# A change to a kernel

A Trainium2 kernel in Tile for eight cores. Each change is traced through the code before it is run; then its result is given, and at the end why.

## The inputs

From the reference program:

~~~python
D_MODEL = 1024
BATCH = 1
SEQ = 256
DEPTH = 2
GRID_W = 64
CTX_LEN = 256
MIX_WIDTH = 2 * D_MODEL
SSD_WIDTH = D_MODEL
SSD_HEAD_DIM = 64
SSD_HEADS = SSD_WIDTH // SSD_HEAD_DIM
SSD_GROUPS = 2
SSD_HPG = SSD_HEADS // SSD_GROUPS
SSD_STATE = 128
SSD_CHUNK = 128
CONV_K = 3
CONV_CH = SSD_WIDTH + 2 * SSD_GROUPS * SSD_STATE
GLA_HEADS = 4
GLA_V_WIDTH = MIX_WIDTH - SSD_WIDTH
GLA_K_WIDTH = GLA_V_WIDTH // 2
GLA_DK = GLA_K_WIDTH // GLA_HEADS
GLA_DV = GLA_V_WIDTH // GLA_HEADS
GLA_GATE_RANK = 16
GLA_GATE_NORM = 16.0
GLA_CHUNK = 64
D_FF = 4 * D_MODEL
EPS = 1e-6
IN_COLS = (2 * SSD_WIDTH + 2 * SSD_GROUPS * SSD_STATE + 2 * SSD_HEADS
           + 2 * GLA_K_WIDTH + 2 * GLA_V_WIDTH + 2 * GLA_GATE_RANK)
kernel_name = 'hybrid_ssd_gla_prefix_dit_block'
_drawn_inputs = setup_float32
def setup_float32(seed: int = 0) -> dict:
    key = jax.random.key(0)
    ks = jax.random.split(key, 24)
    D = D_MODEL
    f32 = jnp.float32
    def nrm(k, shape, scale):
        return jax.random.normal(k, shape, f32) * scale
    dt0 = jnp.exp(jax.random.uniform(ks[10], (DEPTH, 2, SSD_HEADS), f32)
                  * (math.log(0.1) - math.log(0.001)) + math.log(0.001))
    return {
        'x': nrm(ks[0], (BATCH, SEQ, D), 1.0),
        'c': nrm(ks[1], (BATCH, D), 1.0),
        'ctx': nrm(ks[2], (BATCH, CTX_LEN, D), 1.0),
        'c_ctx': nrm(ks[3], (D,), 1.0),
        'w_ada': nrm(ks[4], (DEPTH, D, 6 * D), 0.5 * D ** -0.5),
        'b_ada': nrm(ks[5], (DEPTH, 6 * D), 0.02),
        'norm1_g': 1.0 + nrm(ks[6], (DEPTH, D), 0.02),
        'w_in': nrm(ks[7], (DEPTH, D, IN_COLS), D ** -0.5),
        'conv_w': nrm(ks[8], (DEPTH, CONV_K, CONV_K, CONV_CH), 1.0 / CONV_K),
        'conv_b': nrm(ks[9], (DEPTH, CONV_CH), 0.02),
        'dt_bias': dt0 + jnp.log(-jnp.expm1(-dt0)),
        'a_log': jnp.log(jax.random.uniform(ks[11], (DEPTH, 2, SSD_HEADS), f32, minval=1.0, maxval=16.0)),
        'd_skip': 1.0 + nrm(ks[12], (DEPTH, 2, SSD_HEADS), 0.02),
        'ssd_norm_g': 1.0 + nrm(ks[13], (DEPTH, SSD_WIDTH), 0.02),
        'gla_w2': nrm(ks[14], (DEPTH, 2, GLA_GATE_RANK, GLA_K_WIDTH), GLA_GATE_RANK ** -0.5),
        'gla_b2': nrm(ks[15], (DEPTH, 2, GLA_K_WIDTH), 0.02),
        'gla_norm_g': 1.0 + nrm(ks[16], (DEPTH, GLA_DV), 0.02),
        'w_out': nrm(ks[17], (DEPTH, MIX_WIDTH, D), MIX_WIDTH ** -0.5),
        'norm2_g': 1.0 + nrm(ks[18], (DEPTH, D), 0.02),
        'w_ff1': nrm(ks[19], (DEPTH, D, D_FF), D ** -0.5),
        'w_ff2': nrm(ks[20], (DEPTH, D_FF, D), D_FF ** -0.5),
        'final_norm_g': 1.0 + nrm(ks[21], (D,), 0.02),
    }
def setup_float32(seed=0):
    import zlib
    import numpy as np
    out = dict(_drawn_inputs(seed))
    spreads = {}
    factors = {'norm1_g': 4.978,
     'conv_b': 26.261,
     'd_skip': 200.0,
     'ssd_norm_g': 52.018,
     'gla_b2': 8.0,
     'gla_norm_g': 26.95,
     'norm2_g': 12.348,
     'final_norm_g': 20.732}
    for name, (base, spread) in spreads.items():
        noise = np.random.default_rng([zlib.crc32(name.encode()), seed]).standard_normal(out[name].shape)
        drawn = base * np.exp(spread * noise) if base else spread * noise
        out[name] = __import__('jax').numpy.asarray(drawn.astype(out[name].dtype))
    for name, factor in factors.items():
        out[name] = (out[name] * factor).astype(out[name].dtype)
    return out
def setup_inputs():
    return {k: jnp.asarray(v).astype(jnp.bfloat16) for k, v in setup_float32(0).items()}
~~~

## The kernel

This version passes the check below. Parts that the changes do not touch are left out, as marked.

~~~python
import numpy as np
import ml_dtypes
from concourse import mybir
import concourse.bass as bass
BF = mybir.dt.bfloat16
F32 = mybir.dt.float32
U8 = mybir.dt.uint8
AF = mybir.ActivationFunctionType
OP = mybir.AluOpType
AX = mybir.AxisListType
G8 = [list(range(8))]
EPS = 1e-6
CORES = ("core_a", "core_b", "hbm")
def input_shard_spec():
    return {
        "x": (None, CORES, None),
        "ctx": (None, CORES, None),
        "c": (None, CORES),
        "c_ctx": (CORES,),
        "w_ada": (None, CORES, None),
        "dt_bias": (None, None, CORES),
        "a_log": (None, None, CORES),
# ... lines 23 to 43 left out
    sq = [(kc == mc) & (kj <= mi), (kc == mc) & (kj >= mi), kc == mc, (kc == 0) & (mc >= 0), (kc == 1) & (mc >= 0)]
# ... lines 45 to 52 left out
class Eng:
    def __init__(self, eng, key, strict, pin):
        self.eng, self.key, self.strict, self.pin, self.last = eng, key, strict, pin, None
    def __getattr__(self, name):
        f = getattr(self.eng, name)
        def call(*a, **k):
            i = f(*a, **k)
            if self.key in self.strict and self.last is not None:
                self.pin(i, self.last, "written order")
            self.last = i
            return i
        return call
def bc(ap, axis, n):
    a = ap.unsqueeze(axis)
    s = list(a.shape)
    s[axis] = n
    return a.broadcast_to(s)
def kernel(tc, ins, outs):
    nc = tc.nc
    P_ = nc.gpsimd
    out = outs[0]
    NOSYNC = mybir.DependencyInfo(mybir.DependencyClass.NoSync, mybir.DependencyReason.DATA)
    def after(a, b, why):
        tc.add_manual_dep(a.ins, b.ins.name, NOSYNC, reason=why)
    strict = set()
    V, S_, T_ = Eng(nc.vector, "V", strict, after), Eng(nc.scalar, "S", strict, after), Eng(nc.tensor, "T", strict, after)
    Y_ = Eng(nc.sync, "Y", strict, after)
    last_mm = {}
    def mm(t, o, lhsT, rhs, start, stop):
        i = T_.matmul(o, lhsT, rhs, start=start, stop=stop, skip_group_check=True)
        if id(t) in last_mm:
            after(i, last_mm[id(t)][0], "bank order")
        last_mm[id(t)] = (i, t)
        return i
# ... lines 87 to 90 left out
    with tc.sbuf_pool(name="per", bufs=1) as per, tc.sbuf_pool(name="wk", bufs=2) as wk, \
            tc.psum_pool(name="ps", bufs=1) as pp:
        def PT(shape, dt, name):
            return per.tile(shape, dt, name=name, tag=name)
        cur = {"s": 0}
        OWN = ("raw", "xbc", "qd", "em", "ug", "pay", "rec", "Hb", "Sb")
        def WT(shape, dt, name):
            nb = int(np.prod(shape[1:])) * (4 if dt == F32 else 2)
            if name.startswith(OWN):
                return wk.tile(shape, dt, name=name, tag=name, bufs=1)
            if nb <= 512:
                return wk.tile(shape, dt, name=name, tag=name, bufs=2)
            tag, b = ("k1", 6) if nb <= 1024 else ("k2", 4) if nb <= 2048 else ("k4", 2)
            tag += str(cur["s"])
            return wk.tile(shape, dt, name=name, tag=tag, bufs=b)
        def PS(name, dt=F32, small=False, shape=(128, 512), s=None):
            if "alt" in cur:
                cur["alt"] = s = 1 - cur["alt"]
            tag, b = ("ps0", 4) if small or (cur["s"] if s is None else s) == 0 else ("ps1", 4)
            return pp.tile(list(shape), dt, name=name, tag=tag, bufs=b)
        pid = nc.sync.partition_id()
        SYNC = mybir.DependencyInfo(mybir.DependencyClass.Sync, mybir.DependencyReason.DATA)
        pace = {"n": 0, "prev": []}
        def paced(i):
            if pace["n"]:
                if len(pace["prev"]) >= pace["n"]:
                    hold(i, pace["prev"][-pace["n"]])
                pace["prev"].append(i)
            return i
        def hold(i, prev):
            tc.add_manual_dep(i.ins, prev.ins.name, SYNC, reason="paced load")
# ... lines 122 to 151 left out
        def load_ada(l, part):
            lo, hi, tg = (0, 2048, "wadaA") if part == 0 else (2048, 6144, "wadaB")
            wada[l, part] = PT([128, hi - lo], BF, tg)
            st = 1024 if l else 2048
            for c0 in range(lo, hi, st):
                i = paced(Y_.dma_start(out=wada[l, part][:, c0 - lo:c0 - lo + st], in_=ins["w_ada"][l, :, c0:c0 + st]))
                lastload.append(i)
# ... lines 159 to 170 left out
        def small_loads():
            Y_.dma_start(out=cB[:], in_=d_cb[:, :])
            for h in range(2):
                Y_.dma_start(out=pb[64 * h:64 * h + 64, :, :],
                                  in_=ins["d_skip"][:, :, h].unsqueeze(0).broadcast_to([64, 2, 2]),
                                  allow_slow_non_contiguous=True)
            Y_.dma_start(out=cM[:], in_=d_mg[:, :])
# ... lines 178 to 180 left out
        SEC = {"z": 0, "xs": 1024, "B": 2048, "C": 2304, "q": 2592, "k": 3104, "v": 3616, "r": 4640}
        IDX = {n: i for i, n in enumerate(("xs", "B", "C", "z", "r", "k", "q", "v"))}
        win, wdt, wga = [], [], []
        def win_alloc(l):
            win.append([PT([128, 8, 128], BF, f"win{n}") for n in IDX])
            wdt.append(PT([128, 8, 2, 2], BF, "wdt"))
            wga.append(PT([128, 8, 32], BF, "wga"))
        def load_win(l, names, held=None):
            src = ins["w_in"][l, :, :].rearrange("(k p) n -> p k n", p=128)
            for n in names:
                if n == "dt":
                    for d in range(2):
                        j = paced(Y_.dma_start(out=wdt[l][:, :, d, :], in_=src[:, :, bass.ds(pid * 2 + 2560 + 16 * d, 2)],
                                              allow_slow_non_contiguous=True))
                        if held:
                            hold(j, held)
# ... lines 197 to 213 left out
        def load_wout(l, part=(0, 1), held=None):
            if len(wout) == l:
                wout.append([PT([128, 8, 1024], BF, f"wout{j}") for j in range(2)])
            for j in part:
                for q in range(8):
                    i = paced(Y_.dma_start(out=wout[l][j][:, q, :], in_=ins["w_out"][l, j * 1024 + q * 128:j * 1024 + (q + 1) * 128, :]))
                    if held:
                        hold(i, held)
        def load_f1(l, held=None):
            wf1.append(PT([128, 8, 512], BF, "wf1"))
            for q in range(4):
                i = paced(Y_.dma_start(out=wf1[l][:, 2 * q:2 * q + 2, :],
                                      in_=ins["w_ff1"][l, q * 256:(q + 1) * 256, :].rearrange("(k p) n -> p k n", p=128)))
                if held:
                    hold(i, held)
        def load_f2(l, held=None):
            wf2.append(PT([128, 4, 1024], BF, "wf2"))
            for q in range(4):
                i = paced(Y_.dma_start(out=wf2[l][:, q, :], in_=ins["w_ff2"][l, q * 128:(q + 1) * 128, :]))
                if held:
                    hold(i, held)
# ... lines 235 to 239 left out
        load_win(0, ("dt", "ga"))
        def allgather(dst, src, pat, stream, sizes=None):
            with tc.collective(replica_groups=G8, shared_outs=[dst[:]], sems=1, stream=stream) as cc:
                (rs,) = cc.sems
                inc = cc.remote_dma_broadcast_einops(dst[:], src[:], remote_sem=rs, repeat=pat, sizes=sizes)
                cc.wait_inc(rs, inc, acquire=[dst[:]])
        def alltoall(pairs, stream):
            with tc.collective(replica_groups=G8, shared_outs=[d for d, _ in pairs], sems=1, stream=stream) as cc:
                (rs,) = cc.sems
                inc = 0
                for d, sr in pairs:
                    inc += cc.remote_dma_broadcast_einops(d, sr, remote_sem=rs, rearrange="R p S f -> S p R f")
                cc.wait_inc(rs, inc, acquire=[d for d, _ in pairs])
        def allgather2(dsts, srcs, pat, stream, sizes):
            with tc.collective(replica_groups=G8, shared_outs=[d[:] for d in dsts], sems=2, stream=stream) as cc:
                incs = [cc.remote_dma_broadcast_einops(d[:], sr, remote_sem=rs, repeat=pat, sizes=sizes)
                        for d, sr, rs in zip(dsts, srcs, cc.sems)]
                for d, rs, inc in zip(dsts, cc.sems, incs):
                    cc.wait_inc(rs, inc, acquire=[d[:]])
        def alltoall2(dsts, srcs, stream):
            with tc.collective(replica_groups=G8, shared_outs=[d[:] for d in dsts], sems=2, stream=stream) as cc:
                incs = [cc.remote_dma_broadcast_einops(d[:], sr[:], remote_sem=rs, rearrange="R p S f -> S p R f")
                        for d, sr, rs in zip(dsts, srcs, cc.sems)]
                for d, rs, inc in zip(dsts, cc.sems, incs):
                    cc.wait_inc(rs, inc, acquire=[d[:]])
        def transp(rows, n, name, dt=F32):
            ps = PS("psT", BF, shape=(128, 128))
            T_.transpose(ps[:, 0:n], rows[0:n, :], ident[0:n, 0:n])
            t = PT([128, n], dt, name)
            V.tensor_copy(out=t[:], in_=ps[:, 0:n])
            return t
        omean = []
        for i in range(4):
            if i in (0, 2, 3):
                o_ = PT([128, 128], BF, "om%d" % i)
                V.memset(o_[:], (1.0 / 1024, 0, 1.0 / 512, 1.0 / 256)[i])
                omean.append(o_[:])
            else:
                omean.append(None)
        epsd = PT([128, 1], F32, "epsd")
        V.memset(epsd[:], EPS)
# ... lines 281 to 284 left out
        SETN = {"silu": "silu_and_others", "sp": "softplus", "le": "natural_log_exp_and_others"}
        KIND = {AF.Silu: "silu", AF.Softplus: "sp", AF.Exp: "le", AF.Ln: "le"}
        tab = {"kind": None, "load": None, "ops": []}
        def TA(out, in_, func, **kw):
            kind = KIND[func]
            if tab["kind"] != kind:
                ld = nc.scalar.preload_act_table_set(SETN[kind])
                for f in tab["ops"]:
                    after(ld, f, "act table phase")
                if tab["load"] is not None:
                    after(ld, tab["load"], "act table phase")
                tab.update(kind=kind, load=ld, ops=[])
            i = S_.activation(out=out, in_=in_, func=func, **kw)
            after(i, tab["load"], "act table phase")
            tab["ops"].append(i)
            return i
        wsrc = PT([128, 512], BF, "wsrc")
        V.memset(wsrc[:], 0.0)
        def warm(n):
            ps = PS("warm")
            for _ in range(n):
                T_.matmul(ps[:], wsrc[:, 0:128], wsrc[:], start=True, stop=True, skip_group_check=True)
        strict.add("T")
        warm(8)
        cs = PT([128, 2], BF, "cs")
        cmx = PT([128, 2], F32, "cmx")
        V.tensor_scalar(out=cmx[:], in0=csr[:], scalar1=-80.0, scalar2=None, op0=OP.max)
        cex = PT([128, 2], F32, "cex")
        TA(out=cex[:], in_=cmx[:], func=AF.Exp, scale=-1.0)
# ... lines 314 to 317 left out
        V.tensor_tensor(out=cs[:], in0=csr[:], in1=csg[:], op=OP.mult)
        def ada_mm(ps, off, l, part, behind=None):
            n = 16 if part == 0 else 32
            for t in range(n):
                i = mm(ps, ps[:, off + 2 * t:off + 2 * t + 2], wada[l, part][:, t * 128:(t + 1) * 128], cs[:], True, True)
                if behind is not None and t == 0:
                    after(i, behind, "fill")
        psa0 = PS("psada", small=True)
        def ada_first():
            ada_mm(psa0, 0, 0, 0)
        xsq = WT([64, 1024], BF, "xsq")
        xss = PT([64, 1], F32, "xss")
        V.scalar_tensor_tensor(out=xsq[:], in0=xt[:], scalar=1.0, in1=xt[:], op0=OP.mult, op1=OP.mult, accum_out=xss[:])
# ... lines 331 to 339 left out
        V.tensor_scalar(out=xh[:], in0=xt[:], scalar1=xrs[:], scalar2=None, op0=OP.mult)
# ... lines 341 to 349 left out
        def ug_gather(s):
            ug = WT([128, 8, 256], BF, "ug%d" % s)
            allgather(ug, us[s][0], "R p (k t) -> S p k (R t)", s, dict(k=8))
            ugn.append(ug)
# ... lines 354 to 358 left out
        hres = [PT([128, 8, 32], F32, f"h{s}") for s in range(2)]
# ... lines 360 to 375 left out
            def fin(l, part, off, stage=None):
                c0, c1 = (0, 2) if part == 0 else (2, 6)
                w = (c1 - c0) * 16
                if stage in (None, 0):
                    V.tensor_reduce(out=sm[:, off:off + w], in_=g[:, :, off:off + w].rearrange("p r f -> p f r"), axis=AX.X, op=OP.add)
                if stage == 0:
                    return
                V.tensor_tensor(out=mod[l][:, c0:c1, :, :], in0=sm[:, off:off + w].rearrange("p (c k s) -> p c k s", c=c1 - c0, s=2),
                                in1=bc(p1[:, l * 48 + c0 * 8:l * 48 + c1 * 8].rearrange("p (c k) -> p c k", k=8), 3, 2), op=OP.add)
            return fin
        gsc = {}
        def mkG(l, which):
            base = 96 + 16 * which + 8 * l
            ch = 1 if which == 0 else 4
            t = PT([128, 8, 2], F32, f"G{l}{which}")
            t1 = PT([128, 8, 2], F32, f"Gt{l}{which}")
            V.tensor_scalar(out=t1[:], in0=mod[l][:, ch, :, :], scalar1=1.0, scalar2=None, op0=OP.add)
            V.tensor_tensor(out=t[:], in0=t1[:], in1=bc(p1[:, base:base + 8], 2, 2), op=OP.mult)
            gsc[l, which] = t
# ... lines 395 to 426 left out
        def mk_dskd(l):
            dskd[l] = PT([128, 128], BF, "dskd%d" % l)
            V.tensor_scalar(out=dskd[l][:], in0=ident, scalar1=dsum[:, l:l + 1], scalar2=None, op0=OP.mult)
# ... lines 430 to 432 left out
        V.tensor_scalar(out=nb2[:], in0=p2[:, 34:38], scalar1=-1.0, scalar2=None, op0=OP.mult)
# ... lines 434 to 439 left out
        def rms_sq(s, eng="S"):
            cur["s"] = s
            sq = WT([128, 8, 32], BF, "nsq")
            if eng == "S":
                S_.activation(out=sq[:], in_=hres[s][:], func=AF.Square)
            else:
                V.tensor_tensor(out=sq[:], in0=hres[s][:], in1=hres[s][:], op=OP.mult)
            return sq
        def rms_rs(sq):
            ps = PS("psn")
            for k in range(8):
                mm(ps, ps[:, 0:32], omean[0], sq[:, k, :], k == 0, k == 7)
            ln = WT([128, 32], F32, "nln")
            TA(out=ln[:], in_=ps[:, 0:32], func=AF.Ln, bias=epsd[:])
            rs = WT([128, 32], F32, "nrs")
            TA(out=rs[:], in_=ln[:], func=AF.Exp, scale=-0.5)
            return rs
        def norm_hg(s, l, which, eng="S"):
            cur["s"] = s
            if eng == "V":
                sq = rms_sq(s, eng)
            hg = WT([128, 8, 32], F32, "nhg")
            V.tensor_tensor(out=hg[:], in0=hres[s][:], in1=bc(gsc[l, which][:, :, 1 - s], 2, 32), op=OP.mult)
            return sq if eng == "V" else rms_sq(s), hg
        def norm_mod(s, l, which, sqhg, warmup=0, split=False):
            cur["s"] = s
            si = 1 - s
# ... lines 467 to 481 left out
        def kview(ug, k):
            return ug[k // 4][:, k % 4, :] if isinstance(ug, list) else ug[:, k, :]
        def steps(gen, n=100):
            s0 = cur["s"]
            for _ in range(n):
                if next(gen, "end") == "end":
                    break
            cur["s"] = s0
        TAPS = {0: [4, 3, 5], 1: [4, 0, 1, 2, 3, 5, 6, 7, 8]}
        def proj(l, ug, name, ps, off, ks=range(8)):
            o = ps[:, off:off + 256]
            for k in ks:
                mm(ps, o, win[l][IDX[name]][:, k, :], kview(ug, k), k == 0, k == 7)
        class Conv:
            def __init__(a, l, s, ug):
                a.l, a.s, a.ug = l, s, ug
                a.raw = WT([128, 3, 256], BF, "raw%d" % s)
                a.act = WT([128, 3, 256], BF, "xbc%d" % s)
                a.cv = {}
            def proj(a, n, eng, later=False):
                cur["s"] = a.s
                t = IDX[n]
                ps = PS("psraw")
                proj(a.l, a.ug, n, ps, 0)
                copy = lambda: (S_.copy if eng == "S" else V.tensor_copy)(out=a.raw[:, t, :], in_=ps[:, 0:256])
                return copy if later else copy()
# ... lines 508 to 523 left out
            def silu(a, n):
                cur["s"] = a.s
                t = IDX[n]
                TA(out=a.act[:, t, :], in_=a.cv[n][:, 0:256], func=AF.Silu, bias=p2[:, 28 + 2 * t + a.l:29 + 2 * t + a.l])
            def zr(a, s=None, act=True):
                cur["s"] = a.s
                a.pay = WT([128, 8, 3, 32], BF, "pay%d" % a.s)
                ps = PS("pszr", s=s)
                proj(a.l, a.ug, "z", ps, 0)
                proj(a.l, a.ug, "r", ps, 256)
                a.pszr = ps
                if act:
                    a.zact()
            def one(a, n):
                cur["s"] = a.s
                if n == "z":
                    a.pay = WT([128, 8, 3, 32], BF, "pay%d" % a.s)
                ps = PS("pszr")
                proj(a.l, a.ug, n, ps, 0)
                TA(out=a.pay[:, :, 0 if n == "z" else 2, :], in_=ps[:, 0:256].rearrange("p (r t) -> p r t", r=8), func=AF.Silu)
            def zact(a):
                cur["s"] = a.s
                ps = a.pszr
                TA(out=a.pay[:, :, 0:3:2, :].rearrange("p r a t -> p a r t"),
                   in_=ps[:].rearrange("p (a r t) -> p a r t", a=2, r=8), func=AF.Silu)
        lastG = {}
        def phaseG(l, s, ug, g, mid=None):
# ... lines 551 to 588 left out
        CS = {0: [0, 1, 2, 3], 1: [3, 2, 1, 0]}
        class Mix:
            def __init__(b, l, s, ug, A, G, full, prev=None):
                b.l, b.s, b.ug, b.A, b.G, b.full, b.prev = l, s, ug, A, G, full, prev
                b.nst = 4 if s == 0 else 3
                b.clamped = False
                b.colmid = b.expmid = None
            def k(b, ks=range(8)):
                cur["s"] = b.s
                if ks[0] == 0:
                    b.psk = PS("psk")
                proj(b.l, b.ug, "k", b.psk, 0, ks)
            def kcopy(b):
                cur["s"] = b.s
                b.kt = WT([128, 256], BF, "kt")
                S_.copy(out=b.kt[:], in_=b.psk[:, 0:256])
            def q(b):
                cur["s"] = b.s
                psq = PS("psq")
                proj(b.l, b.ug, "q", psq, 0)
                b.psq = psq
            def qcopy(b):
                cur["s"] = b.s
                b.qt = WT([128, 256], BF, "qt")
                S_.copy(out=b.qt[:], in_=b.psq[:, 0:256])
            def kq(b):
                cur["s"] = b.s
                psk = PS("pskq")
                proj(b.l, b.ug, "k", psk, 0)
                proj(b.l, b.ug, "q", psk, 256)
                kqt = WT([128, 2, 256], BF, "kq")
                S_.copy(out=kqt[:].rearrange("p a t -> p (a t)"), in_=psk[:])
                b.kt, b.qt = kqt[:, 0, :], kqt[:, 1, :]
            def v(b, eng="S"):
                cur["s"] = b.s
                psv = PS("psv")
                for m in range(2):
                    for k in range(8):
                        mm(psv, psv[:, m * 128:(m + 1) * 128], b.ug[:, k, m * 128:(m + 1) * 128],
                           win[b.l][IDX["v"]][:, k, :], k == 0, k == 7)
                b.vp = WT([128, 2, 128], BF, "vp")
                (S_.copy if eng == "S" else V.tensor_copy)(out=b.vp[:], in_=psv[:, 0:256].rearrange("p (m n) -> p m n", m=2))
            def cols(b):
                b.cols1()
                b.cols2()
            def cols1(b, R=True):
                cur["s"] = b.s
                dt, b.mdt = b.G["dt"]
                b.dt = dt
                fl = lambda t: t[:].rearrange("p d m h -> p (d m h)")
                adt = WT([128, 2, 2, 2], F32, "adt")
                V.tensor_tensor(out=adt[:], in0=dt[:], in1=bc(aneg[:, 4 * b.l:4 * b.l + 4].rearrange("p (d h) -> p d h", d=2), 2, 2),
                                op=OP.mult)
                ahl = WT([128, 2, 8], BF, "ahl")
# ... lines 643 to 654 left out
                V.tensor_copy(out=cl[:], in_=psc[:, 32:64])
                b.cc = WT([128, 32], F32, "cc")
                V.tensor_tensor(out=b.cc[:], in0=psc[:, 0:32], in1=cl[:], op=OP.add)
                b.dif = WT([128, 8], F32, "dif")
                V.tensor_tensor(out=b.dif[:], in0=b.cc[:, 8:16], in1=b.cc[:, 0:8], op=OP.subtract)
                if b.full:
                    b.chl = WT([128, 2, 8], BF, "chl")
                    V.tensor_copy(out=b.chl[:, 0, :], in_=b.cc[:, 0:8])
                    V.tensor_tensor(out=b.chl[:, 1, :], in0=b.cc[:, 0:8], in1=b.chl[:, 0, :], op=OP.subtract)
                    b.R = WT([128, 2, 8, 64], BF, "R")
                    b.colsR(((0, V), (1, P_)) if R else ((1, P_),))
            def colsR(b, xe=((0, V),)):
                for x, e in xe:
                    e.tensor_tensor(out=b.R[:, x, :, :], in0=bc(im, 1, 8), in1=bc(b.chl[:, x, :], 2, 64), op=OP.mult)
            def cols2(b):
                cur["s"] = b.s
                b.bcu = b.G["bcu"]
                b.bl = WT([128, 2, 4], F32, "bl")
                bcu4 = b.bcu[:].rearrange("p d (c i) -> p d c i", i=64)
                V.tensor_copy(out=b.bl[:, 0, :], in_=bcu4[:, 0, :, 63])
                V.tensor_copy(out=b.bl[:, 1, :], in_=bcu4[:, 1, :, 0])
                b.dd = WT([128, 2, 256], F32, "gdd")
                P_.tensor_tensor(out=b.dd[:].rearrange("p d (c i) -> p (d c) i", i=64),
                                 in0=bc(b.bl[:].rearrange("p d c -> p (d c)"), 2, 64),
                                 in1=b.bcu[:].rearrange("p d (c i) -> p (d c) i", i=64), op=OP.subtract)
            def diff(b, eng=None):
                cur["s"] = b.s
                psD = PS("psD")
                if eng is not None:
                    mm(psD, psD[:].rearrange("p (d a i) -> p d a i", d=2, a=4), ident, bc(negm[:], 2, 4), True, False)
                for x in (1, 0):
                    mm(psD, psD[:], sqf[:, 2, :], b.R[:, x, :, :].rearrange("p a i -> p (a i)"), x == 1 and eng is None, x == 0 and eng is not None)
                if eng is not None:
                    b.psD = psD
                    return
                for x in range(2):
                    mm(psD, psD[:].rearrange("p (a i) -> p a i", a=8), nid[:], bc(b.chl[:, x, :], 2, 64), False, x == 1)
                b.psD = psD
            def diff2(b):
                t = WT([128, 512], F32, "dsub")
                V.tensor_tensor(out=t[:].rearrange("p (a i) -> p a i", a=8), in0=b.psD[:].rearrange("p (a i) -> p a i", a=8),
                                in1=bc(b.cc[:, 0:8], 2, 64), op=OP.subtract)
                b.psD, b.clamped = t, True
            def exps(b):
                b.exps_a()
                b.exps_m()
            def exps_a(b):
                cur["s"] = b.s
                wst0 = WT([128, 8], F32, "wst0")
                TA(out=wst0[:], in_=b.dif[:], func=AF.Exp)
                b.dec = WT([128, 2, 2, 2, 2], F32, "dec")
                TA(out=b.dec[:].rearrange("p c d m h -> p (c d m h)"), in_=b.cc[:, 16:32], func=AF.Exp)
                if b.l == 0 or not b.full:
                    b.gdec_a()
                b.wst = WT([128, 8], F32, "wst")
                V.tensor_tensor(out=b.wst[:], in0=wst0[:], in1=b.dt[:].rearrange("p d m h -> p (d m h)"), op=OP.mult)
                b.wb = WT([128, 2, 4, 64], BF, "wb")
                P_.tensor_copy(out=b.wb[:].rearrange("p d a q -> p (d a) q"), in_=bc(b.wst[:], 2, 64))
                if b.full:
                    b.F = WT([128, 8], F32, "Fc")
                    TA(out=b.F[:], in_=b.cc[:, 0:8], func=AF.Exp)
                    if b.expmid:
                        b.expmid()
                    b.ki = WT([128, 2, 256], BF, "gei")
                    TA(out=b.ki[:], in_=b.bcu[:], func=AF.Exp, scale=1.0 / 16)
                b.ke = WT([128, 2, 256], BF, "gee")
                if not b.full:
                    TA(out=b.ke[:], in_=b.dd[:], func=AF.Exp, scale=-1.0 / 16)
                if b.full:
# ... lines 724 to 732 left out
                    b.D = WT([128, 8, 64], F32, "D")
                    S_.activation(out=b.D[:].rearrange("p a i -> p (a i)"), in_=b.psD[:], func=AF.Relu, scale=-1.0)
                    TA(out=b.M[:].rearrange("p d a i -> p (d a) i"), in_=b.D[:], func=AF.Exp, scale=-1.0)
            def gdec_a(b):
                b.gdec = WT([128, 2, 4], F32, "gdec")
                TA(out=b.gdec[:], in_=b.bl[:], func=AF.Exp, scale=-1.0 / 16)
            def exps_m(b, part=0, eng=None):
                if part in (0, 1):
                    V.tensor_tensor(out=b.ke[:], in0=bc(b.kt[:], 1, 2), in1=b.ke[:], op=OP.mult)
                if b.full and part in (0, 4):
                    (eng or V).tensor_tensor(out=b.ki[:], in0=bc(b.kt[:], 1, 2), in1=b.ki[:], op=OP.mult)
                if b.full and part in (0, 2):
                    (eng or V).tensor_tensor(out=b.qd[:], in0=bc(b.qt[:], 1, 2), in1=b.qd[:], op=OP.mult)
                if b.full and part in (0, 3):
                    (eng or V).tensor_tensor(out=b.M[:], in0=b.M[:], in1=b.mdt[:], op=OP.mult)
            def gstates(b, eng="S"):
                cur["s"] = b.s
                pskt = PS("pskt", BF)
                for d in range(2):
                    for m in range(2):
                        T_.transpose(pskt[:, (d * 2 + m) * 128:(d * 2 + m + 1) * 128], b.ke[:, d, m * 128:(m + 1) * 128], ident)
                keT = WT([128, 2, 2, 128], BF, "keT")
                (S_.copy if eng == "S" else V.tensor_copy)(out=keT[:].rearrange("p d m n -> p (d m n)"), in_=pskt[:])
                b.keT = keT
            def gupd(b):
                cur["s"] = b.s
                keT = b.keT
                b.psu = [PS("psu%d" % c2) for c2 in range(2)]
                for c2 in range(2):
                    sl = slice(64 * c2, 64 * c2 + 64)
                    for d in range(2):
                        for m in range(2):
                            mm(b.psu[c2], b.psu[c2][:, (2 * d + m) * 128:(2 * d + m + 1) * 128], keT[sl, d, m, :], b.vp[sl, m, :],
                               True, True)
            def grec(b, part=0):
                cur["s"] = b.s
# ... lines 769 to 772 left out
                for i in range(b.nst) if part == 0 else range(1) if part == 1 else range(1, b.nst):
                    for d in range(2):
                        c = CS[d][i]
                        last = b.s == 0 and i == 3
                        H = b.gHc[d]
# ... lines 778 to 793 left out
            def gatt(b, s=None):
                cur["s"] = b.s
                psat = PS("psat", s=s)
                for d in range(2):
                    for m in range(2):
                        sl = slice(m * 128, (m + 1) * 128)
                        mm(psat, psat[:, (d * 2 + m) * 128:(d * 2 + m + 1) * 128], b.ki[:, d, sl], b.qd[:, d, sl], True, True)
                b.attm = attms[b.s]
                V.copy_predicated(out=b.attm[:], mask=bc(mgl, 2, 2), data=psat[:].rearrange("p (d m i) -> p d m i", d=2, m=2))
            def tok(b, eng="S", xw=True):
                cur["s"] = b.s
                act = b.A.act
                psx = PS("psxb", BF)
                for t in range(2):
                    for m in range(2):
                        T_.transpose(psx[:, (2 * t + m) * 128:(2 * t + m + 1) * 128], act[:, t, m * 128:(m + 1) * 128], ident)
                b.psx = psx
                if eng:
                    b.tokc(eng)
                if xw:
                    b.tokw()
            def tokc(b, eng):
                cur["s"] = b.s
                b.xb = WT([128, 2, 2, 128], BF, "xb")
                (S_.copy if eng == "S" else V.tensor_copy)(out=b.xb[:].rearrange("p a m n -> p (a m n)"), in_=b.psx[:])
            def tokw(b):
                b.xw = WT([128, 2, 4, 64], BF, "xw")
                V.tensor_tensor(out=b.xw[:].rearrange("p d a q -> p d (a q)"), in0=bc(b.xb[:, 0, :, :].rearrange("p m n -> p (m n)"), 1, 2),
                                in1=b.wb[:].rearrange("p d a q -> p d (a q)"), op=OP.mult)
# ... lines 823 to 835 left out
            def states(b):
                cur["s"] = b.s
                b.pss = [PS("psst%d" % c2) for c2 in range(2)]
                for c2 in range(2):
                    sl = slice(64 * c2, 64 * c2 + 64)
                    for d in range(2):
                        for m in range(2):
                            if 2 * m + c2 in CS[d][:b.nst]:
                                mm(b.pss[c2], b.pss[c2][:, (2 * d + m) * 128:(2 * d + m + 1) * 128], b.xb[sl, 1, m, :],
                                   b.xw[sl, d, 2 * m:2 * m + 2, :].rearrange("p h q -> p (h q)"), True, True)
            def rec(b):
# ... lines 847 to 850 left out
                for i in range(b.nst):
                    for d in range(2):
                        c = CS[d][i]
                        H = Hc[d]
# ... lines 855 to 873 left out
            def yo(b, s=None):
                cur["s"] = b.s
                CT = b.A.act[:, 2, :]
# ... lines 877 to 901 left out
            def y1(b):
                cur["s"] = b.s
                for c2 in range(2):
                    sl = slice(64 * c2, 64 * c2 + 64)
                    for m in range(2):
                        for d in range(2):
                            if b.entry[d][2 * m + c2] is not zst:
                                mm(b.psy[c2], b.psy[c2][:, m * 64:(m + 1) * 64], b.tt[sl, d, m, :], ident[sl, sl], False, False)
                pay = b.A.pay
                for c2 in range(2):
                    zv = pay[:, :, 0, :].rearrange("p (m c e) t -> p m c e t", m=2, c=2)[:, :, c2, :, :]
                    V.tensor_tensor(out=zv, in0=b.psy[c2][:, 0:128].rearrange("p (m e t) -> p m e t", m=2, e=2), in1=zv, op=OP.mult)
            def o(b, eng="S"):
# ... lines 915 to 923 left out
                for n_, (d, c) in enumerate(inter):
                    mm(pso, pso[:, c * 64:(c + 1) * 64], b.gentry[d][c][:], b.qd[:, d, c * 64:(c + 1) * 64], False, n_ == len(inter) - 1)
                (S_.copy if eng == "S" else V.tensor_copy)(out=pay[:, :, 1, :], in_=pso[:, 0:256].rearrange("p (r t) -> p r t", r=8))
            def send(b):
                cur["s"] = b.s
                pay = b.A.pay
                b.got = WT([128, 8, 3, 32], BF, "rec%d" % b.s)
                alltoall([(b.got[:].rearrange("p r a t -> p r (a t)"), pay[:].rearrange("p r a t -> p r (a t)"))], b.s)
        def outproj(l, s, rec, eng="S"):
            cur["s"] = s
            si = 1 - s
            ysq = WT([128, 8, 2, 32], BF, "osq")
            S_.activation(out=ysq[:], in_=rec[:, :, 0:2, :], func=AF.Square)
            hg = WT([128, 2, 8, 32], BF, "ohg")
            V.tensor_tensor(out=hg[:, 0, :, :], in0=rec[:, :, 0, :], in1=bc(p2[:, 8 + 8 * l:16 + 8 * l], 2, 32), op=OP.mult)
            og = WT([128, 8, 32], BF, "oog")
            W = P_ if eng == "V" else V
# ... lines 941 to 946 left out
            psA = PS("psoA")
            def ssd(ct):
                cur["s"] = s
                for g in range(2):
                    for r in range(4 * g, 4 * g + 4):
                        mm(psA, psA[:, (g * 8 + ct) * 32:(g * 8 + ct + 1) * 32], wout[l][0][:, r, ct * 128:(ct + 1) * 128], hg[:, 0, r, :],
                           r % 4 == 0, r % 4 == 3)
            ssd(0)
            ssd(1)
            yield
            cur["s"] = s
            pst = PS("psos")
            pv = pst[:, 0:192].rearrange("p (g t) -> p g t", g=6)
            for r in range(8):
                mm(pst, pv[:, r // 4, :], omean[2], ysq[:, r, 0, :], r == 0, False)
            for r in range(8):
                mm(pst, pv[:, 2 + r // 2, :], omean[3], ysq[:, r, 1, :], False, r == 7)
            lns = WT([128, 6, 32], F32, "olns")
            TA(out=lns[:], in_=pv, func=AF.Ln, bias=epsd[:])
            rs = WT([128, 6, 32], F32, "ors")
            TA(out=rs[:], in_=lns[:], func=AF.Exp, scale=-0.5)
            for ct in range(2, 8):
                yield
                ssd(ct)
            yield
            cur["s"] = s
            hn = WT([128, 8, 32], BF, "ohn")
            ta = WT([128, 2, 8, 32], F32, "ota")
            def m_hn():
                V.tensor_tensor(out=hn[:].rearrange("p (g s) t -> p g s t", g=4),
                                in0=hg[:, 1, :, :].rearrange("p (g s) t -> p g s t", g=4), in1=bc(rs[:, 2:6, :], 2, 2), op=OP.mult)
            def m_ta():
                V.tensor_tensor(out=ta[:], in0=psA[:].rearrange("p (g k t) -> p g k t", g=2, k=8), in1=bc(rs[:, 0:2, :], 2, 8), op=OP.mult)
            for f in (m_hn, m_ta):
                f()
                yield
            cur["s"] = s
            gate = bc(mod[l][:, 2, :, si], 2, 32)
            tb = WT([128, 8, 32], F32, "otb")
            V.tensor_tensor(out=tb[:], in0=ta[:, 0, :, :], in1=ta[:, 1, :, :], op=OP.add)
            V.tensor_tensor(out=tb[:], in0=tb[:], in1=gate, op=OP.mult)
            V.tensor_tensor(out=tb[:], in0=tb[:], in1=hres[s][:], op=OP.add)
            ps = PS("psop")
            for ct in range(8):
                yield
                cur["s"] = s
                for r in range(8):
                    mm(ps, ps[:, ct * 32:(ct + 1) * 32], wout[l][1][:, r, ct * 128:(ct + 1) * 128], hn[:, r, :], r == 0, r == 7)
            yield
            cur["s"] = s
            tmp = WT([128, 8, 32], F32, "rtmp")
            V.tensor_tensor(out=tmp[:], in0=ps[:, 0:256].rearrange("p (k t) -> p k t", k=8), in1=gate, op=OP.mult)
            V.tensor_tensor(out=hres[s][:], in0=tb[:], in1=tmp[:], op=OP.add)
        class Ffn:
            def __init__(f, l, s, u2):
                f.l, f.s, f.u2, f.split = l, s, u2, isinstance(u2, list)
                cur["s"] = s
                f.hid = WT([128, 4, 256], BF, "hid")
                f.nsp = 2 if f.split else 1
                f.nct = [6, 2] if f.split else [8]
                f.pf, f.pq, f.snds = {}, {}, None
            def up(f, ct, ks=range(8)):
                cur["s"] = f.s
                if ks[0] == 0:
                    f.pf[ct] = PS("psf1")
                for k in ks:
                    mm(f.pf[ct], f.pf[ct][:, 0:256], wf1[f.l][:, k, ct * 128:(ct + 1) * 128], kview(f.u2, k), k == 0, k == 7)
                if ks[-1] == 7:
                    rl = WT([128, 256], BF, "rl")
                    S_.activation(out=rl[:], in_=f.pf[ct][:, 0:256], func=AF.Relu)
                    f.last = V.tensor_tensor(out=f.hid[:, ct, :], in0=rl[:], in1=f.pf[ct][:, 0:256], op=OP.mult)
            def down(f, c2, ks=range(4)):
                cur["s"] = f.s
                if f.snds is None:
                    f.snds = [WT([128, 8, 32 * n], BF, "fsnd%d" % q) for q, n in enumerate(f.nct)]
                    f.svs = [t[:].rearrange("p r (c t) -> p c r t", t=32) for t in f.snds]
                two = f.split and c2 == 3
                if ks[0] == 0:
                    f.pq[c2] = [PS("psf2")] * 2 if not two else [PS("psf2"), PS("psf2")]
                for ci in range(2):
                    ct, b = 2 * c2 + ci, f.pq[c2][ci]
                    for k in ks:
                        mm(b, b[:, ci * 256:(ci + 1) * 256], wf2[f.l][:, k, ct * 128:(ct + 1) * 128], f.hid[:, k, :],
                           (two or ci == 0) and k == 0, (two or ci == 1) and k == 3)
                if ks[-1] == 3:
                    for ci in range(2):
                        ct, b = 2 * c2 + ci, f.pq[c2][ci]
                        o = f.svs[ct // 6 if f.split else 0][:, ct % 6 if f.split else ct, :, :]
                        i_ = b[:, ci * 256:(ci + 1) * 256].rearrange("p (r t) -> p r t", r=8)
                        g_ = mod[f.l][:, 5, ct, 1 - f.s:2 - f.s]
                        if (ci if two else c2) % 2 == 0:
                            f.last = S_.activation(out=o, in_=i_, func=AF.Copy, scale=g_)
                        else:
                            f.last = V.tensor_scalar(out=o, in0=i_, scalar1=g_, scalar2=None, op0=OP.mult)
            def send(f):
                cur["s"] = f.s
                f.rcvs = [WT([128, 8, 32 * n], BF, ("ug%d" if f.split else "frcv%d") % q) for q, n in enumerate(f.nct)]
                if f.split:
                    alltoall2(f.rcvs, f.snds, f.s)
                else:
                    alltoall([(f.rcvs[0][:], f.snds[0][:])], f.s)
            def fin(f):
                cur["s"] = f.s
                ps = PS("psrs")
                for q in range(f.nsp):
                    lo, hi = (0, 192, 256)[q:q + 2] if f.split else (0, 256)
                    for r in range(8):
                        mm(ps, ps[:, lo:hi], ident, f.rcvs[q][:, r, :], r == 0, r == 7)
                V.tensor_tensor(out=hres[f.s][:], in0=ps[:, 0:256].rearrange("p (k t) -> p k t", k=8), in1=hres[f.s][:], op=OP.add)
        ug = ugn
        nid = PT([128, 128], BF, "nid")
        i = V.tensor_scalar(out=nid[:], in0=ident, scalar1=-1.0, scalar2=None, op0=OP.mult)
        after(i, iug, "startup order")
        zst = PT([128, 128], BF, "zst")
        V.memset(zst[:], 0.0)
        dsum = PT([128, 2], F32, "dsum")
        ids = V.tensor_tensor(out=dsum[:], in0=pb[:, :, 0], in1=pb[:, :, 1], op=OP.add)
        after(ids, iug, "startup order")
        for l in range(2):
            mk_dskd(l)
        G0 = [{}, {}]
        gG = [phaseG(0, s, ug[s], G0[s]) for s in range(2)]
        a0, a1 = [Conv(0, s, ug[s]) for s in range(2)]
        b0 = Mix(0, 0, ug[0], a0, G0[0], True)
        b1 = Mix(0, 1, ug[1], a1, G0[1], True, b0)
        strict.update("TY")
        pace["n"] = 3
# ... lines 1074 to 1110 left out
        a1.proj("C", "S")
        psa = PS("psada", small=True)
        ada_mm(psa, 0, 0, 1)
        ada0 = ada_ex(psa, 64, "b", behind=b0.pool)
# ... lines 1115 to 1184 left out
        for ct in range(3):
# ... lines 1186 to 1190 left out
        for c2 in range(4):
# ... lines 1192 to 1222 left out
        aL, gL = Conv(1, 1, ugl), phaseG(1, 1, ugl, Gl, lambda: bC.tok(None, xw=False))
        bL = Mix(1, 1, ugl, aL, Gl, True, bC)
        bL.colmid = lambda: bC.tokc("V")
        bL.expmid = bL.kcopy
        warm(1)
        bC.gupd()
        steps(gL, 1)
# ... lines 1230 to 1239 left out
        bC.tokw()
        cp = aL.proj("B", "V", True)
        bL.diff("V")
        bL.diff2()
# ... lines 1244 to 1275 left out
        bL.o("V")
        load_f2(1, V.last)
        del cur["alt"]
        bL.send()
        warm(5)
        steps(outproj(1, 1, bL.got))
        warm(4)
        f = Ffn(1, 1, norm_mod(1, 1, 1, norm_hg(1, 1, 1), 7, True))
        for h in range(2):
            for ct in range(4):
                f.up(ct, range(4 * h, 4 * h + 4))
        f.down(0, range(3))
        f.down(1, range(3))
        f.down(0, range(3, 4))
        f.down(1, range(3, 4))
        f.down(2)
        f.down(3)
        f.send()
        warm(6)
        f.fin()
        sq = WT([128, 8, 4, 32], BF, "fsq")
        S_.activation(out=sq[:, :, 0:2, :], in_=bc(hres[1][:], 2, 2), func=AF.Square)
        V.tensor_tensor(out=sq[:, :, 2:4, :], in0=bc(hres[1][:], 2, 2), in1=bc(hres[1][:], 2, 2), op=OP.mult)
        hg = WT([128, 8, 32], BF, "nhg")
        V.tensor_tensor(out=hg[:], in0=hres[1][:], in1=bc(p2[:, 0:8], 2, 32), op=OP.mult)
        pst = PS("psft")
        for k in range(8):
            mm(pst, pst[:, 0:1], sq[:, k, :, :].rearrange("p q t -> p (q t)"), omean[0][:, 0:1], k == 0, k == 7)
        pso = PS("psfo", BF)
        for k in range(8):
            q = k // 2
            T_.transpose(pso[32 * q:32 * q + 32, (k % 2) * 128:(k % 2) * 128 + 128], hg[:, k, :], ident, tile_position=(0, 32 * q))
        lnf = WT([128, 1], F32, "lnf")
        TA(out=lnf[:], in_=pst[:, 0:1], func=AF.Ln, bias=epsd[:])
        rsf = WT([128, 1], F32, "rsf")
        TA(out=rsf[:], in_=lnf[:], func=AF.Exp, scale=-0.5)
        fo = PT([128, 256], BF, "fo")
        V.tensor_scalar(out=fo[:], in0=pso[:, 0:256], scalar1=rsf[:], scalar2=None, op0=OP.mult)
        fg = PT([128, 8, 256], BF, "fg")
        allgather(fg, fo, "R p f -> S p R f", 1)
        for q in range(4):
            (nc.sync, nc.scalar)[q % 2].dma_start(
                out=out[0, :, q * 256:(q + 1) * 256].rearrange("(r t) c -> t r c", t=32), in_=fg[32 * q:32 * q + 32, :, :])
~~~

## The check

Each version is built for the chip and then run in the instruction-level simulator with its race detector on. The run must end, and the outputs must be finite and agree with the reference within bounds. A version can fail by a data race, a semaphore race, a deadlock, NaN or inf, wrong values, a read of memory that it has not written, or a refusal by the build. The simulator fills memory that was never written with NaN and refuses most reads of bytes that still belong to an earlier tile. Tile gives a tile its slot at its first write; tiles of one tag take their slots in the order in which the code first writes them, while other ready work may be reordered; a deadlock over slots is found when the kernel is built.

## Change 1, to the kernel above

~~~diff
--- before.py
+++ after.py
@@ -257,7 +257,7 @@
                 for d, rs, inc in zip(dsts, cc.sems, incs):
                     cc.wait_inc(rs, inc, acquire=[d[:]])
         def alltoall2(dsts, srcs, stream):
-            with tc.collective(replica_groups=G8, shared_outs=[d[:] for d in dsts], sems=2, stream=stream) as cc:
+            with tc.collective(replica_groups=G8, shared_outs=[d[:] for d in dsts], sems=len(dsts), stream=stream) as cc:
                 incs = [cc.remote_dma_broadcast_einops(d[:], sr[:], remote_sem=rs, rearrange="R p S f -> S p R f")
                         for d, sr, rs in zip(dsts, srcs, cc.sems)]
                 for d, rs, inc in zip(dsts, cc.sems, incs):
@@ -1002,8 +1002,8 @@
                 f.l, f.s, f.u2, f.split = l, s, u2, isinstance(u2, list)
                 cur["s"] = s
                 f.hid = WT([128, 4, 256], BF, "hid")
-                f.nsp = 2 if f.split else 1
-                f.nct = [6, 2] if f.split else [8]
+                f.nsp = 3 if f.split else 1
+                f.nct = [4, 2, 2] if f.split else [8]
                 f.pf, f.pq, f.snds = {}, {}, None
             def up(f, ct, ks=range(8)):
                 cur["s"] = f.s
@@ -1031,16 +1031,16 @@
                 if ks[-1] == 3:
                     for ci in range(2):
                         ct, b = 2 * c2 + ci, f.pq[c2][ci]
-                        o = f.svs[ct // 6 if f.split else 0][:, ct % 6 if f.split else ct, :, :]
+                        o = f.svs[max(0, c2 - 1) if f.split else 0][:, ct if not f.split or ct < 4 else ci, :, :]
                         i_ = b[:, ci * 256:(ci + 1) * 256].rearrange("p (r t) -> p r t", r=8)
                         g_ = mod[f.l][:, 5, ct, 1 - f.s:2 - f.s]
-                        if (ci if two else c2) % 2 == 0:
+                        if (ci if f.split and c2 > 1 else c2) % 2 == 0:
                             f.last = S_.activation(out=o, in_=i_, func=AF.Copy, scale=g_)
                         else:
                             f.last = V.tensor_scalar(out=o, in0=i_, scalar1=g_, scalar2=None, op0=OP.mult)
             def send(f):
                 cur["s"] = f.s
-                f.rcvs = [WT([128, 8, 32 * n], BF, ("ug%d" if f.split else "frcv%d") % q) for q, n in enumerate(f.nct)]
+                f.rcvs = [WT([128, 8, 32 * n], BF, "frcv%d" % q) for q, n in enumerate(f.nct)]
                 if f.split:
                     alltoall2(f.rcvs, f.snds, f.s)
                 else:
@@ -1049,7 +1049,7 @@
                 cur["s"] = f.s
                 ps = PS("psrs")
                 for q in range(f.nsp):
-                    lo, hi = (0, 192, 256)[q:q + 2] if f.split else (0, 256)
+                    lo, hi = (0, 128, 192, 256)[q:q + 2] if f.split else (0, 256)
                     for r in range(8):
                         mm(ps, ps[:, lo:hi], ident, f.rcvs[q][:, r, :], r == 0, r == 7)
                 V.tensor_tensor(out=hres[f.s][:], in0=ps[:, 0:256].rearrange("p (k t) -> p k t", k=8), in1=hres[f.s][:], op=OP.add)
@@ -1291,16 +1291,15 @@
         f.down(2)
         f.down(3)
         f.send()
-        warm(6)
+        warm(5)
         f.fin()
-        sq = WT([128, 8, 4, 32], BF, "fsq")
-        S_.activation(out=sq[:, :, 0:2, :], in_=bc(hres[1][:], 2, 2), func=AF.Square)
-        V.tensor_tensor(out=sq[:, :, 2:4, :], in0=bc(hres[1][:], 2, 2), in1=bc(hres[1][:], 2, 2), op=OP.mult)
+        sq = WT([128, 8, 32], BF, "fsq")
+        S_.activation(out=sq[:], in_=hres[1][:], func=AF.Square)
         hg = WT([128, 8, 32], BF, "nhg")
         V.tensor_tensor(out=hg[:], in0=hres[1][:], in1=bc(p2[:, 0:8], 2, 32), op=OP.mult)
         pst = PS("psft")
         for k in range(8):
-            mm(pst, pst[:, 0:1], sq[:, k, :, :].rearrange("p q t -> p (q t)"), omean[0][:, 0:1], k == 0, k == 7)
+            mm(pst, pst[:, 0:1], bc(sq[:, k, :], 1, 4), omean[0][:, 0:1], k == 0, k == 7)
         pso = PS("psfo", BF)
         for k in range(8):
             q = k // 2
~~~

### Trace

1. The hunks, in order.
- `alltoall2`: `sems=2` becomes `sems=len(dsts)`; the semaphore count follows the list.
- `Ffn.__init__`: `nsp` 3 and `nct` `[4, 2, 2]` when split; widths of `fsnd*` and `frcv*` change.
- `down`: index into `f.svs`, and the engine choice for c2 = 2.
- `send`: receive tiles are always named `frcv%d`, so they leave tags `ug0`, `ug1` for size tags.
- `fin`: column bounds `(0, 128, 192, 256)` in PSUM tile `psrs`.
- tail: `warm(5)`; `fsq` shrinks to [128, 8, 32] and is written by one ScalarE op; the statistic's stationary operand becomes `bc(sq[:, k, :], 1, 4)`.

2. Semaphores. Could three transfers share or miss a semaphore? With three destinations `cc.sems` has three entries. `zip(dsts, srcs, cc.sems)` gives (frcv0, fsnd0, s0), (frcv1, fsnd1, s1), (frcv2, fsnd2, s2). The second loop zips `dsts`, `cc.sems`, `incs` in the same order, and `cc.wait_inc(rs, inc, acquire=[d[:]])` waits each on its own count. No semaphore has two streams of increments in this collective. `shared_outs=[d[:] for d in dsts]` lists all three. In the printed code `alltoall2` is called only from `Ffn.send` when split. This closes on the second loop.

3. Do send and receive shapes agree? `snds` and `rcvs` use `[128, 8, 32 * n]` with n = 4, 2, 2: 128, 64 and 64 columns per rank on both sides. The pattern "R p S f -> S p R f" takes f from the tile. Total 4+2+2 = 8 ct blocks.

4. Indices in `down`. `f.svs[q]` is `p c r t` with c of size 4, 2, 2. For c2 = 0: `max(0, -1)` = 0, ct 0 and 1. c2 = 1: `max(0, 0)` = 0, ct 2 and 3. c2 = 2: tile 1, ct 4 and 5, both not below 4, so ci 0 and 1. c2 = 3: tile 2, ct 6 and 7, ci 0 and 1. All eight blocks are written once, inside bounds. For a non-split instance the tile is 0 and the index is `ct`, since `not f.split` holds. Every byte of `fsnd0..2` is written before `f.send()`.

5. Engine choice. For c2 = 2 split, ci = 0 goes to ScalarE and ci = 1 to VectorE, yet `two` is false, so both halves lie in one bank: `[PS("psf2")] * 2`. Is that a PSUM bank collision? ScalarE reads columns 0 to 255, VectorE 256 to 511 of the same tile and bank; the Trainium skill's PSUM page says that two engines reading one bank and quadrant together raise an error. Both accesses name the same tile `b`, and Tile's bank-level tracking orders any same-bank pair on two engines within a tensor. The cost is lost overlap, not a conflict. The operands are legal: ScalarE and VectorE may read PSUM, `g_` is a [128, 1] scalar, and the output is bf16 in SBUF.

6. Accumulation in that bank. For c2 = 2, start is true only at ci = 0, k = 0, so bits are cleared once; ci = 1 finds clear bits, overwrites at k = 0, then adds. For c2 = 3 each ci has its own bank and own start. These flags use `two`, whose definition `f.split and c2 == 3` is unaltered. For c2 = 0 and 1, k 0 to 2 and then k 3 use the retained `f.pq[c2]`.

7. `fin`. q = 0: slice (0, 128), rhs width 128. q = 1: (128, 192), width 64. q = 2: (192, 256), width 64. Start is true at r = 0 of each q. Does the start at q = 1 harm q = 0's sums? It clears bits over the bank but not data, and q = 0's eight matmuls have already been issued; PE matmuls complete in program order and `mm` also pins "bank order". No later matmul adds to columns 0 to 127. Closed by the loop order q outside, r inside. Column ct*32+t matches `rearrange("p (k t) -> p k t", k=8)`: tile 1's first block begins at 128 = 4*32, tile 2's at 192 = 6*32.

8. New tags. `OWN` has no prefix that matches "frcv". `frcv0` is 8*128*2 = 2048 bytes, so tag `k21` with four slots; `frcv1` and `frcv2` are 1024 bytes, tag `k11` with six. `fsnd0` also falls to `k21` (it was 3072 bytes, `k41`); `fsnd1`, `fsnd2` go to `k11`.

9. Can these slots form a cycle? In `k21` the order near the end is `hid`, `fsnd0`, `frcv0`. Even with two normed tiles ahead on that tag, their last reads are in `up`, before any `down` completes; `frcv0` then waits only for readers that do not need it. The next former user of `k21`, the old `fsq`, is gone. In `k11` the order is `fsnd1`, `fsnd2`, `frcv1`, `frcv2`, four in six slots; earlier users such as `rtmp` and the f32 `nhg` are read before `hid` exists. The final bf16 `nhg` is 512 bytes, on its own tag. norm_mod's tiles are left out, but their product `u2` is consumed by `up`. No cycle is found.

10. Does a remote write land in a slot still read by an older tile on a peer? The tiles are declared in `shared_outs`, which makes the collective account for the destination's release on each core; the same declaration covers `frcv0` of the non-split path in a rotating `k4` slot. `fin` reads each tile after `acquire=[d[:]]`.

11. Space. `fsq` becomes a 512-byte own tag with two buffers, 1 KiB. The other tiles reuse existing tag sizes. The growth is small and the total cannot be formed.

12. `warm(5)` only drops one dummy matmul to its own PSUM tile; nothing reads it.

13. `fsq`. One `S_.activation(out=sq[:], in_=hres[1][:], func=AF.Square)` writes all 256 elements per partition; the matmul reads k = 0 to 7, all written. The VectorE half removed wrote only copies q = 2, 3.

14. The stationary operand. `bc(sq[:, k, :], 1, 4)` is [128, 4, 32] with steps 0 and 1. Does column order agree? Column j = 32q + t reads sq[:, k, t], the same value that the old tile held in all four q. Output partition 32q+t thus holds the mean square of token t, matching `pso[32 * q:32 * q + 32, ...]` and `scalar1=rsf[:]`.

15. Is a zero step legal there? The SBUF page of the Trainium skill says partitions come from dim 0 and later dims are element steps and counts; dim 0 here steps one row over 128 partitions. Step 0 by 4 and step 1 by 32 fit that encoding, with 128 columns. As a moving operand a broadcast occurs in `bc(negm[:], 2, 4)`; a broadcast stationary operand is not among the printed calls. The fast weight load takes four chunks of 32 columns, and the skill does not say how it treats a zero outer step; speed or a builder's shape check could depend on this. No printed line shows a refusal.

16. Weighing: indices, semaphores, bounds, flags and slots all close. The riskiest new access is the zero-step stationary operand, closed by the element-step rule and by the full write of `sq`; the residual doubt is a build refusal of its three-dimensional form. Next is the shared bank of c2 = 2, closed by Tile's bank ordering. The forecast is that the version will pass.

Verdict before the run: it passes the check (chance of passing: 77 in 100).

### Result

The version was refused by the build.

~~~text
AssertionError: matmul: the stationary operand (lhsT) lowers to [[256, 128], [0, 4], [1, 32]], which must be a [K, M] pattern with exactly one free dimension (got 3 dims including the partition dim); slice or rearrange lhsT so its free dims merge (the compiler back end: "RHS AP can only have one free dimension")
~~~

## Trying a fix

The message's pattern is `bc(sq[:, k, :], 1, 4)` in the `pst` matmul. [256, 128] is the partition step of the [128, 8, 32] tile, whose row has 8 * 32 = 256 elements; [0, 4] is the broadcast and [1, 32] the tokens. Steps 0 and 1 cannot merge, so two free dimensions remain where one is demanded. The changed matmul line sets this off; steps 15 and 16 raised the doubt but let it pass. One repair is to supply 128 contiguous columns holding the 32 token squares four times. The broadcast belongs on the activation's input, with the four copies stored in `sq`: the kernel before the change read `hres[1]` so, at the same rank. The single ScalarE write stays. The other printed stationary operands are slices with one free dimension; the printed broadcasts in matmuls are moving operands.

~~~diff
--- before.py
+++ after.py
@@ -1294,11 +1294,11 @@
         warm(5)
         f.fin()
-        sq = WT([128, 8, 32], BF, "fsq")
-        S_.activation(out=sq[:], in_=hres[1][:], func=AF.Square)
+        sq = WT([128, 8, 4, 32], BF, "fsq")
+        S_.activation(out=sq[:], in_=bc(hres[1][:], 2, 4), func=AF.Square)
         hg = WT([128, 8, 32], BF, "nhg")
         V.tensor_tensor(out=hg[:], in0=hres[1][:], in1=bc(p2[:, 0:8], 2, 32), op=OP.mult)
         pst = PS("psft")
         for k in range(8):
-            mm(pst, pst[:, 0:1], bc(sq[:, k, :], 1, 4), omean[0][:, 0:1], k == 0, k == 7)
+            mm(pst, pst[:, 0:1], sq[:, k, :, :].rearrange("p q t -> p (q t)"), omean[0][:, 0:1], k == 0, k == 7)
         pso = PS("psfo", BF)
         for k in range(8):
~~~

The dimensions of 4 and 32 now merge into one run of 128, and one activation writes all 1024 elements per partition before the matmuls. At 2048 bytes `fsq` returns to tag `k21`, behind `hid`, `fsnd0` and `frcv0` in four slots, so no slot cycle appears and the tag does not grow. The remaining risk is a fault in the three-way exchange or its new tags that the build refusal hid; their indices and semaphores close. Chance of passing: 88 in 100.

The patched version passed the check.

The pass confirms that the merged stationary operand is accepted and that the three-way exchange with its new tags passes beside it; no run tested those hunks alone, and the patched version was not run on a chip. The patch cures the fault and adds no explicit ordering edge; `fsq` only takes its turn in the rotating slots of `k21` again. It gives up the smaller `fsq`: the tile takes 2048 bytes per partition again and returns to `k21`, while the single ScalarE write stays.

## Why change 1 failed

The deciding rule comes from the message: the stationary operand, `lhsT` in `mm`, takes exactly one free dimension. The SBUF page gives the general encoding of several step and count pairs, so the builder's rule is narrower. Two free dims merge only where the outer step equals the inner step times its count, here 32*1 = 32. Before the change the four stored copies met that through `rearrange("p q t -> p (q t)")`.

On a chip. The build refuses this version, so no program exists and nothing reaches a chip.

The trace in hindsight. Step 15 went wrong. It reached the right operand, then argued "Step 0 by 4 and step 1 by 32 fit that encoding" from the general operand format. It set a builder's shape check aside with "No printed line shows a refusal", which closes on the absence of a rule. The moving operand `bc(negm[:], 2, 4)` says nothing about the stationary side.

The diff held the clue: the removed operand carried an explicit merge to one free dim of 128. Printed stationary operands such as `keT[sl, d, m, :]` and `wout[l][1][:, r, ct * 128:(ct + 1) * 128]` each have one free dim.

Step 16 repeated the error when it called the operand "closed by the element-step rule and by the full write of `sq`"; neither bears on the number of free dims. It named the residual doubt of a build refusal and still forecast a pass.

Step 14's value mapping is correct. The slot order of step 9 holds for the patched version with one difference: `fsq` is again first written after `frcv0` in `k21`, and the build found no deadlock there.

To carry over. When a change gives a matmul's `lhsT` a new access pattern, such as a zero-step broadcast in place of stored copies, write out the [step, count] list and check that the free dims merge into one; a broadcast accepted as the moving operand does not show that the stationary operand takes it.
